# Two-layer trunk of recurrent, retention and spatial-gating branches with final normalisation

A Trainium2 kernel in Tile, and a series of changes to it. Each change is traced through the code, then its result is given.

Each of two layers normalises the residual `hT`, projects it into recurrent, retention and spatial-gating branches, adds their outputs back and applies a gated per-layer embedding. The weights listed in `plan()` arrive by DMA in its order; each is split into a high and a low FP32R part, and `mm3` adds three products per block in PSUM. `step` issues one unit of work at a time: weight prefetch, the matmuls of `pe`, delayed work from `side`, up to `n_bg` operations from `bg` and `n_lazy` from `lazy`, then the eviction. The two 512-column value projections are formed by the seven Strassen-style products of `FAST`. Dependences between instructions follow the order in which the code issues them, and a tile waits for a slot of its tag until an earlier holder has no use left.

## The inputs

The reference program's inputs, by name, type and shape:

~~~text
x: float32 [1, 512, 1024]
p: float32 [2, 1, 512, 256]
positions: int32 [1, 512]
mix_norm: float32 [2, 1024]
w_in: float32 [2, 1024, 6144]
lru_conv_w: float32 [2, 4, 768]
lru_conv_b: float32 [2, 768]
lru_w_a: float32 [2, 8, 96, 96]
lru_b_a: float32 [2, 768]
lru_w_x: float32 [2, 8, 96, 96]
lru_b_x: float32 [2, 768]
lru_lambda: float32 [2, 768]
ret_norm: float32 [2, 768]
sgu_ln_g: float32 [2, 512]
sgu_ln_b: float32 [2, 512]
sgu_w_s: float32 [2, 4, 128, 128]
sgu_b_s: float32 [2, 4, 128]
w_out: float32 [2, 2048, 1024]
ple_norm: float32 [2, 1024]
w_ple_gate: float32 [2, 1024, 1024]
w_ple_proj: float32 [2, 256, 1024]
final_norm: float32 [1024]
~~~

## The kernel

This version passes the check below.

~~~python
from collections import deque
from contextlib import ExitStack
import numpy as np
import concourse.bass as bass
import concourse.tile as tile
from concourse import mybir
from concourse._compat import with_exitstack
F32 = mybir.dt.float32
F32R = mybir.dt.float32r
I32 = mybir.dt.int32
AF = mybir.ActivationFunctionType
ALU = mybir.AluOpType
P = 128
DM, S, DEPTH = 1024, 512, 2
KD = DM // P
NH, DH = 6, 128
D_LRU, D_RET, D_SGU = 768, 768, 512
RET_DECAY = 1.0 - 2.0 ** (-5.0 - np.arange(6))
CHUNK_DECAY = [float(x) for x in RET_DECAY**128]
OFF = {"xl": 0, "gl": 768, "q": 1536, "k": 2304, "v": 3072, "gr": 3840, "u": 4608, "vs": 5120, "gs": 5632}
EPS = 1e-6
LB, NB = 96, 8
LRU_GROUPS = [(0, 1), (2, 3), (4, 5), (6, 7)]
FAST = (("W11", "x11", "X"), ("W21", "x12", "Z"), ("Ta", "u1", "Y"), ("Tc", "v2", "X"), ("Tb", "v3", "X"), ("Td", "x22", "X"), ("W22", "u4", "Y"))
FIRST = ("W11", "W21", "Ta")
RSQRT_MAGIC = 1597463007.0
ROUND = 12582912.0
V_MIX, V_PLE, V_FIN, V_CW, V_CB, V_BA, V_BX, V_LAM, V_RN = 0, 16, 32, 40, 88, 100, 116, 132, 148
V_LG, V_LB, NVEC = 160, 168, 176
LOOK = 4
WARM = 11
def plan():
    out = []
    for l in range(DEPTH):
        out += [(l, "in", OFF["xl"] + P * f, 1024) for f in range(6)]
        out += [(l, "fast", (name, c), 1024) for name, _, _ in FAST for c in range(2)]
        lg = [(l, "lg", g, 2 * LB * len(LRU_GROUPS[g])) for g in range(4)]
        for c in range(4):
            if c % 2 == 1:
                out += [lg[c // 2]]
            out += [(l, "in", OFF["u"] + P * c, 1024), (l, "in", OFF["gs"] + P * c, 1024)]
        out += [(l, "osg", 0, 1024), (l, "osg", 1, 1024), lg[2], (l, "osg", 2, 1024), (l, "osg", 3, 1024), lg[3]]
        for h in range(NH):
            if h == 4:
                out += [(l, "inv", (OFF["v"] + P * h, kh), 1024) for kh in range(2)]
            out += [(l, "in", OFF[n] + P * h, 1024) for n in ("k", "q", "gr")]
        out += [(l, "in", OFF["gl"] + P * f, 1024) for f in range(6)]
        for f in range(0, 8, 2):
            out += [(l, "oret", f, 768), (l, "oret", f + 1, 768), (l, "olru", f, 768), (l, "olru", f + 1, 768)]
        out += [(l, "p", 0, 1024)]
        for f in range(8):
            out += [(l, "gate", P * f, 1024)]
            if f % 4 == 0:
                out += [(l, "pp", f // 4, 1024)]
    return out
def blocks_of(chunk):
    l, kind, idx, n = chunk
    if kind != "fast":
        return [chunk]
    return [(l, "quad", (q, idx[1]), n) for q in {"Ta": ("W12",), "Tc": ("W22",), "Tb": ("W12", "W22"), "Td": ("W21",)}.get(idx[0], idx[:1])]
def stored():
    return list(dict.fromkeys(b for chunk in plan() for b in blocks_of(chunk)))
def rows(chunk):
    return LB if chunk[1] == "lg" else P
SLOTS = [
    {"y": range(0, 16), "uy": range(16, 32), "v": range(36, 40), "vs": range(32, 36), "xc": range(16, 20), "sgu": range(22, 30), "v45": (30, 31),
     "ret": list(range(22, 30)) + list(range(32, 36)), "lru": list(range(36, 40)) + list(range(16, 22)) + [30, 31], "p": range(32, 36)},
    {"y": range(16, 32), "uy": range(0, 16), "v": range(36, 40), "vs": range(32, 36), "xc": range(0, 4), "sgu": range(6, 14), "v45": (14, 15),
     "ret": list(range(6, 14)) + list(range(32, 36)), "lru": list(range(36, 40)) + list(range(0, 6)) + [14, 15], "p": range(0, 4)},
    {"y": range(0, 0)},
]
@with_exitstack
def trunk(ctx, tc, a):
    nc = tc.nc
    cp = ctx.enter_context(tc.tile_pool(name="cp", bufs=1))
    wp = ctx.enter_context(tc.tile_pool(name="wp", bufs=4))
    tp = ctx.enter_context(tc.tile_pool(name="tp", bufs=2))
    ps = ctx.enter_context(tc.tile_pool(name="ps", bufs=4, space=bass.MemoryType.PSUM))
    V, SC, G, T = nc.vector, nc.scalar, nc.gpsimd, nc.tensor
    def f32(t):
        return t.bitcast(F32)
    def slot_tiles(slots, name):
        return [cp.tile([P, S], F32, tag=f"a{s}", name=f"{name}{i}") for i, s in enumerate(slots)]
    def act_tiles(slots, name):
        t = [cp.tile([P, S], F32R, tag=f"a{s}", name=f"{name}{i}") for i, s in enumerate(slots)]
        return list(zip(t[0::2], t[1::2]))
    chunks = plan()
    at, offs = 0, {}
    for b in stored():
        offs[b] = at
        at += rows(b) * b[3]
    st = {"raw": 0, "cv": 0, "use": 0}
    raws, ready, sums = {}, {}, {}
    def halves(i, n):
        return [slice(0, n // 2), slice(n // 2, n)] if i < 2 else [slice(0, n)]
    def source(b):
        return a["wall"][offs[b] : offs[b] + rows(b) * b[3]].rearrange("(p c) -> p c", p=rows(b))
    def after(i):
        l, kind, idx, n = chunks[i]
        before = {"Ta": "W11", "Tc": "Ta", "Td": "Tc"}.get(idx[0]) if kind == "fast" else None
        return chunks.index((l, kind, (before, idx[1]), n)) if before else -1
    def emit_raw():
        i = st["raw"]
        l, kind, idx, n = chunks[i]
        m = rows(chunks[i])
        running = kind == "fast" and idx[0] in ("W11", "Ta", "Tc", "Td")
        if after(i) >= 0:
            r = sums[idx[1]]
        elif running:
            r = sums[idx[1]] = wp.tile([P, 1024], F32, tag="rawq", name=f"rawq{i}", bufs=2)
        else:
            r = wp.tile([P, 1024], F32, tag="raw", name=f"raw{i}")
        for k, b in enumerate(blocks_of(chunks[i])):
            if k or after(i) >= 0:
                G.dma_start(out=r, in_=source(b), accum_op=ALU.add)
            else:
                for c in halves(i, n):
                    nc.sync.dma_start(out=r[:m, c], in_=source(b)[:, c])
        raws[i] = r
        st["raw"] += 1
    def emit_cv():
        i = st["cv"]
        l, kind, idx, n = chunks[i]
        r = raws.pop(i)
        if kind == "p":
            x = act_tiles(SLOTS[l]["p"], f"p{l}_")
            for k in range(2):
                SC.copy(x[k][0], r[:, S * k : S * k + S])
                V.tensor_sub(x[k][1], r[:, S * k : S * k + S], f32(x[k][0]))
            ready[i] = x
        else:
            hi = wp.tile([P, 1024], F32R, tag="whi", name=f"whi{i}")
            lo = wp.tile([P, 1024], F32R, tag="wlo", name=f"wlo{i}")
            m = rows(chunks[i])
            for c in halves(i, n):
                if i < 2:
                    V.tensor_copy(hi[:m, c], r[:m, c])
                else:
                    SC.copy(hi[:m, c], r[:m, c])
                if kind == "in" and idx < OFF["gl"] and i > 3:
                    SC.activation(lo[:m, c], r[:m, c], AF.Copy, scale=-1.0)
                    G.dma_start(out=lo[:m, c], in_=source(chunks[i])[:, c], accum_op=ALU.add)
                else:
                    V.tensor_sub(lo[:m, c], r[:m, c], f32(hi[:m, c]))
            ready[i] = (hi, lo)
        st["cv"] += 1
    def prefetch(upto):
        while st["cv"] < min(upto, len(chunks)):
            while st["raw"] < min(st["cv"] + 3, len(chunks)) and after(st["raw"]) < st["cv"]:
                emit_raw()
            emit_cv()
    def take(l, kind, idx):
        i = st["use"]
        assert chunks[i][:3] == (l, kind, idx), (chunks[i], l, kind, idx)
        prefetch(i + 1)
        st["use"] += 1
        return ready.pop(i)
    bg = deque()
    lazy = deque()
    side = []
    def step(pe, evict=None, look=LOOK, n_bg=3, pre=None, n_lazy=1):
        prefetch(st["use"] + look)
        pe()
        for e in side:
            e[0] -= 1
        while side and side[0][0] <= 0:
            side.pop(0)[1]()
        for _ in range(min(n_bg, len(bg))):
            bg.popleft()()
        for _ in range(min(n_lazy, len(lazy))):
            lazy.popleft()()
        if pre:
            pre()
        if evict:
            evict()
    def drain():
        while bg:
            bg.popleft()()
    def mm3(out, wh, wl, xh, xl, first, last, more=False):
        T.matmul(out, wh, xh, start=first, stop=False, skip_group_check=more)
        T.matmul(out, wh, xl, start=False, stop=False, skip_group_check=more)
        T.matmul(out, wl, xh, start=False, stop=last, skip_group_check=more)
    def bank(tag="mm", bufs=4, shape=(P, S), name="acc"):
        return ps.tile(list(shape), F32, tag=tag, name=name, bufs=bufs)
    cst = cp.tile([P, 4], F32, name="cst")
    V.memset(cst[:, 0:1], float(np.float32(np.pi / 2)))
    V.memset(cst[:, 1:2], 1e-34)
    SC.activation(cst[:, 2:3], cst[:, 0:1], AF.Square)
    vec = cp.tile([P, NVEC], F32, name="vec")
    nc.scalar.dma_start(out=vec, in_=a["vecs"])
    hT = cp.tile([P, KD, S], F32, name="hT")
    for d in range(KD):
        nc.sync.dma_start(out=hT[:, d, :], in_=a["xT"][:, d, :])
        if d < 2:
            emit_raw()
    spt = tp.tile([P, S], F32, tag="r0", name="spt")
    lam, *sp_tmp = [spt[:, 2 * NB * i : 2 * NB * i + 2 * NB] for i in range(5)]
    nc.sync.dma_start(out=lam, in_=a["vecs"][:, V_LAM : V_LAM + 2 * NB])
    ident = cp.tile([P, P], F32, name="ident")
    nc.sync.dma_start(out=ident, in_=a["ident"])
    inv = cp.tile([P, 2], F32, name="inv")
    nc.sync.dma_start(out=inv, in_=a["rope_c"])
    retc = cp.tile([P, 3 * NH], F32, name="retc")
    nc.sync.dma_start(out=retc, in_=a["ret_c"])
    cosT = cp.tile([P, S], F32, name="cosT")
    sinT = cp.tile([P, S], F32, name="sinT")
    posi = cosT.bitcast(I32)
    nc.sync.dma_start(out=posi, in_=a["positions"].partition_broadcast(P))
    ones = cp.tile([P, P], F32, name="ones")
    V.memset(ones, 1.0)
    mask = cp.tile([P, P], F32, name="mask")
    G.affine_select(mask, ones, pattern=[[1, P]], compare_op=ALU.is_ge, fill=0.0, base=0, channel_multiplier=-1)
    onesr = cp.tile([P, P], F32R, name="onesr")
    V.tensor_copy(onesr, ones)
    warm = bank("o", 1, name="warm")
    for _ in range(WARM):
        T.matmul(warm[:, :P], ones, ones, start=True, stop=True)
    def ret_c(i, h):
        return retc[:, NH * i + h : NH * i + h + 1]
    def col(base, i):
        return vec[:, base + i : base + i + 1]
    def rsqrt(v, n):
        y = tp.tile([P, n], F32, tag="rs_y", name="rs_y", bufs=4)
        t = tp.tile([P, n], F32, tag="rs_t", name="rs_t", bufs=4)
        V.tensor_scalar(y.bitcast(I32), v.bitcast(I32), -0.5, RSQRT_MAGIC, op0=ALU.mult, op1=ALU.add)
        for _ in range(3):
            V.tensor_mul(t, y, y)
            V.scalar_tensor_tensor(t, t, -0.5, v, op0=ALU.mult, op1=ALU.mult)
            V.scalar_tensor_tensor(y, t, 1.5, y, op0=ALU.add, op1=ALU.mult)
        return y
    nrm = {}
    def norm_tile(d, wbase, x):
        h = hT[:, d, :]
        if x is not None:
            SC.activation(x[d][0], h, AF.Copy, scale=col(wbase, d))
            V.scalar_tensor_tensor(x[d][1], h, col(wbase, d), f32(x[d][0]), op0=ALU.mult, op1=ALU.subtract)
        norm_square(d, slice(0, S))
    def norm_square(d, c):
        n = c.stop - c.start
        sq = tp.tile([P, S], F32, tag="sq", name=f"sq{d}")
        SC.activation(sq[:, :n], hT[:, d, c], AF.Square)
        if d == 0:
            nrm["acc"] = tp.tile([P, S], F32, tag="m2", name="nacc")
            nrm["sq0"] = sq
        elif d == 1:
            V.tensor_add(nrm["acc"], nrm["sq0"], sq)
        else:
            if n < S and d == KD - 1:
                nrm["last"] = sq
            else:
                (V if d == KD - 1 else G).tensor_add(nrm["acc"][:, c], nrm["acc"][:, c], sq[:, :n])
    def norm_stat(t0=0, nt=4, diag=True):
        v = tp.tile([P, nt], F32, tag="nv", name="nv")
        if diag:
            pst = bank("st", 1, (P, 4), name="nst")
            for t in range(nt):
                T.matmul(pst[:, t : t + 1], nrm["acc"][:, P * (t0 + t) : P * (t0 + t) + P], ones[:, 0:1], start=True, stop=True)
            V.tensor_scalar(v, pst, 1.0 / DM, EPS, op0=ALU.mult, op1=ALU.add)
        else:
            pst = [bank(tag, 1, (P, 1), name="nst" + tag) for tag in ("st", "o")]
            for t in range(nt):
                T.matmul(pst[t], nrm["acc"][:, P * (t0 + t) : P * (t0 + t) + P], ones[:, 0:1], start=True, stop=False)
            for t in range(nt):
                T.matmul(pst[t], nrm["last"][:, P * t : P * t + P], ones[:, 0:1], start=False, stop=True)
            for t in range(nt):
                V.tensor_scalar(v[:, t : t + 1], pst[t], 1.0 / DM, EPS, op0=ALU.mult, op1=ALU.add)
        r = rsqrt(v, nt)
        if not diag:
            return r
        rh = tp.tile([P, 4], F32R, tag="rh", name="rh")
        rl = tp.tile([P, 4], F32R, tag="rl", name="rl")
        V.tensor_copy(rh, r)
        V.tensor_sub(rl, r, f32(rh))
        nrm["dg"] = [tp.tile([P, S], F32R, tag=t, name="n" + t, bufs=b) for t, b in (("sgm", 1), ("sq", 2))]
        for x, dg in zip((rh, rl), nrm["dg"]):
            for t in range(4):
                V.tensor_scalar(dg[:, P * t : P * t + P], ident, f32(x)[:, t : t + 1], None, op0=ALU.mult)
        nrm["r"] = r
    def norm_bcast():
        R = bank("st", 1, name="nR")
        T.matmul(R, onesr, nrm["dg"][0], start=True, stop=False)
        T.matmul(R, onesr, nrm["dg"][1], start=False, stop=True)
        nrm["R"] = tp.tile([P, S], F32, tag="R", name="R", bufs=1)
        SC.copy(nrm["R"], R)
        rn = tp.tile([P, 8], F32, tag="rn", name="rn")
        V.tensor_copy(rn[:, 0:4], nrm["r"])
        V.tensor_mul(rn[:, 4:8], nrm["r"], nrm["r"])
        nrm["rn"] = rn
    def feat_steps(l, y, kinds, evicts, look=LOOK, n_bg=3, mid=None, n_lazy=1):
        accs = []
        def pe():
            ws = [take(l, *k) for k in kinds]
            for _ in kinds:
                accs.append(bank())
            for k in range(KD):
                for acc, (wh, wl) in zip(accs, ws):
                    mm3(acc, wh[:, P * k : P * k + P], wl[:, P * k : P * k + P], *y[k], k == 0, k == KD - 1)
            if mid:
                mid()
        step(pe, lambda: [e(acc) for e, acc in zip(evicts, accs)], look=look, n_bg=n_bg, n_lazy=n_lazy)
    def tok_steps(l, y, off, evict):
        ws = []
        for th in range(2):
            accs = []
            def pe():
                if not ws:
                    ws.extend([take(l, "inv", (off, 0)), take(l, "inv", (off, 1))])
                acc = bank(shape=(P, 2, 256))
                accs.append(acc)
                for j in range(2):
                    t = slice(P * (2 * th + j), P * (2 * th + j) + P)
                    for k in range(KD):
                        wh, wl = ws[k // 4]
                        c = slice(256 * (k % 4), 256 * (k % 4) + 256)
                        mm3(acc[:, j, :], y[k][0][:, t], y[k][1][:, t], wh[:, c], wl[:, c], k == 0, k == KD - 1)
            step(pe, lambda: evict(th, accs[0]), look=LOOK if th == 0 else LOOK - 2)
    def split_to(x, src, e=None):
        SC.copy(x[0], src)
        (e or V).tensor_sub(x[1], src, f32(x[0]))
    def silu_scaled(acc, name):
        x = tp.tile([P, S], F32, tag="sg", name=f"sx{name}", bufs=3)
        V.tensor_mul(x, acc, nrm["R"])
        SC.activation(x, x, AF.Silu)
        return x
    def parts(x, bits, n):
        out = []
        for _ in range(n):
            if x == 0.0:
                break
            e = np.floor(np.log2(x))
            q = 2.0 ** (e - bits + 1)
            h = np.floor(x / q) * q
            out.append(float(h))
            x -= h
        return out
    def rope_tables():
        ang, n1, n2, tmp = slot_tiles((20, 21, 30, 31), "rope")
        big = 2 * np.pi * 2.0**14
        c1 = parts(big, 9, 5)
        c2 = parts(2 * np.pi, 9, 5)
        p2 = float(np.float32(2 * np.pi))
        def red(n, c, out=ang, x=ang):
            return lambda: V.scalar_tensor_tensor(out, n, -c, x, op0=ALU.mult, op1=ALU.add)
        def first():
            V.tensor_copy(ang, posi)
            V.tensor_scalar(ang, ang, inv[:, 0:1], None, op0=ALU.mult)
        def rnd(n, m, x=ang):
            def f():
                V.tensor_scalar(n, x, float(1.0 / m), ROUND, op0=ALU.mult, op1=ALU.add)
                V.tensor_scalar(n, n, -ROUND, None, op0=ALU.add)
            return f
        def last():
            V.tensor_scalar(ang, ang, float(np.float32(3.1415925)), -float(np.float32(3.1415925)), op0=ALU.min, op1=ALU.max)
            SC.activation(sinT, ang, AF.Sin, scale=inv[:, 1:2])
            SC.activation(n1, ang, AF.Abs)
            SC.activation(cosT, n1, AF.Sin, scale=-1.0, bias=cst[:, 0:1])
        ops = [first, rnd(n1, big), red(n1, c1[0]), red(n1, c1[1])]
        ops += [red(n1, c1[2], out=tmp), red(n1, c1[3], out=tmp, x=tmp), rnd(n2, 2 * np.pi, x=tmp), red(n2, c2[0])]
        ops += [red(n1, c1[2]), red(n2, c2[1]), red(n1, c1[3]), red(n2, c2[2]), red(n1, c1[4]), red(n2, c2[3]), red(n2, c2[4])]
        ops += [rnd(n1, 2 * np.pi), red(n1, p2), red(n1, 2 * np.pi - p2), last]
        return ops
    sp4 = cp.tile([P, 2 * NB], F32, name="sp4")
    spm8 = cp.tile([P, 2 * NB], F32, name="spm8")
    def softplus():
        e, d, s, q = sp_tmp
        V.tensor_scalar(d, lam, -1.0, None, op0=ALU.mult)
        V.tensor_tensor(e, lam, d, op=ALU.max)
        SC.activation(e, e, AF.Exp, scale=-1.0)
        V.tensor_scalar(s, e, 2.0, None, op0=ALU.add)
        V.reciprocal(s, s)
        V.tensor_mul(s, s, e)
        V.tensor_mul(q, s, s)
        V.tensor_scalar(e, q, 1.0 / 17, 1.0 / 15, op0=ALU.mult, op1=ALU.add)
        for k in (13, 11, 9, 7, 5, 3, 1):
            V.tensor_mul(e, e, q)
            V.tensor_scalar(e, e, 1.0 / k, None, op0=ALU.add)
        V.tensor_mul(e, e, s)
        V.tensor_scalar(d, d, 0.0, None, op0=ALU.max)
        V.scalar_tensor_tensor(d, e, 2.0, d, op0=ALU.mult, op1=ALU.add)
        V.tensor_scalar(sp4, d, 4.0, None, op0=ALU.mult)
        V.tensor_scalar(spm8, d, -8.0, None, op0=ALU.mult)
    y = act_tiles(SLOTS[0]["y"], "y0_")
    norm_tile(0, V_MIX, y)
    prefetch(1)
    for d in range(1, KD):
        norm_tile(d, V_MIX, y)
    def norm_finish():
        norm_stat()
        norm_bcast()
    for l in range(DEPTH):
        U = cp.tile([LB, NB, S], F32, tag="U", name="U")
        xc = {}
        def lru_split(g):
            def f():
                for b, x in zip(LRU_GROUPS[g], act_tiles(SLOTS[l]["xc"], f"xc{l}{g}_")):
                    SC.copy(x[0][:LB], U[:, b, :])
                    V.tensor_sub(x[1][:LB], U[:, b, :], f32(x[0])[:LB])
                    xc[b] = x
            return f
        uy = act_tiles(SLOTS[l]["uy"], f"uy{l}_")
        def fast_sums(j):
            z = [tp.tile([P, S], F32, tag="sq", name=f"fz{j}{i}") for i in range(2)]
            e = [tp.tile([P, 2, 256], F32, tag="m2", name=f"fe{j}{i}") for i in range(2)]
            def sums():
                for i in range(2):
                    SC.activation(z[i], hT[:, 2 * j + i, :], AF.Copy, scale=col(V_MIX + 8 * l, 2 * j + i))
                n1, n2 = slice(0, 256), slice(256, 512)
                V.tensor_sub(e[0][:, 0, :], z[0][:, n2], z[1][:, n2])
                V.tensor_sub(e[0][:, 1, :], e[0][:, 0, :], z[0][:, n1])
                V.tensor_sub(e[1][:, 0, :], z[0][:, n1], z[0][:, n2])
                V.tensor_add(e[1][:, 1, :], z[1][:, n1], e[0][:, 1, :])
            def split():
                for i in range(2):
                    split_to(uy[2 * j + i], e[i].rearrange("p a b -> p (a b)"))
            return [sums, split]
        def fast_operand(name, k, t):
            if name[0] == "x":
                x, c = y[2 * k + int(name[2]) - 1], 256 * (int(name[1]) - 1)
            else:
                i = ("u1", "v2", "v3", "u4").index(name)
                x, c = uy[2 * k + i // 2], 256 * (i % 2)
            c = slice(c + P * t, c + P * t + P)
            return x[0][:, c], x[1][:, c]
        def blocks(c):
            at = P * c
            while at < P * c + P:
                b, r = divmod(at, LB)
                n = min(LB - r, P * c + P - at)
                yield b, r, at - P * c, n
                at += n
        xs_at = slot_tiles([*SLOTS[l]["vs"], *SLOTS[l]["v"][2:]], f"xs{l}_")
        def conv(c):
            xs = xs_at[c]
            def taps():
                u = tp.tile([P, S], F32, tag="r1", name=f"xcv{c}")
                SC.activation(u, xs, AF.Identity, scale=col(V_CW, l * 24 + 18 + c), bias=col(V_CB, l * 6 + c))
                for j in range(1, 4):
                    V.scalar_tensor_tensor(u[:, j:], xs[:, : S - j], col(V_CW, l * 24 + 6 * (3 - j) + c), u[:, j:], op0=ALU.mult, op1=ALU.add)
                for b, r, r0, n in blocks(c):
                    nc.scalar.dma_start(out=U[r : r + n, b, :], in_=u[r0 : r0 + n, :])
            def f(acc):
                V.tensor_mul(xs, acc, nrm["R"])
                lazy.append(taps)
            return f
        feat_steps(l, y, [("in", 0), ("in", P)], [conv(0), conv(1)], mid=norm_finish)
        bg.extend([f for j in range(4) for f in fast_sums(j)])
        for c in range(2, 6):
            feat_steps(l, y, [("in", P * c)], [conv(c)], n_lazy=0)
            if l == 0 and c == 2:
                softplus()
        rn = nrm["rn"]
        bs = cp.tile([P, 512], F32, tag="qk", name="bs")
        ws = cp.tile([P, 4, P], F32, tag="qq", name="ws")
        bt = cp.tile([P, 512], F32, tag="qt", name="bt")
        nc.sync.dma_start(out=bs, in_=a["sgu_b_s"][l].partition_broadcast(P))
        nc.sync.dma_start(out=ws, in_=a["wsT"][l])
        G.affine_select(ws, ws, pattern=[[0, 4], [1, P]], compare_op=ALU.is_ge, fill=0.0, base=0, channel_multiplier=-1)
        vs = slot_tiles(SLOTS[l]["vs"], f"vs{l}_")
        v4 = slot_tiles(SLOTS[l]["v"], f"v{l}_")
        bst = tp.tile([P, 4, 2, 6], F32, tag="bst", name="bst", bufs=1)
        mv = tp.tile([P, 4, 2], F32, tag="mv", name="mv", bufs=1)
        def ln_stats(t):
            for c in range(2):
                V.bn_stats(bst[:, t, c, :], vs[t][:, 256 * c : 256 * c + 256])
        banks = {}
        def fast_step(name, xn, at):
            first = name in FIRST
            def pe():
                ws = [take(l, "fast", (name, c)) for c in range(2)]
                if first:
                    banks[at] = [bank("sc", 2) if at == "Z" else bank() for _ in range(2)]
                for t in range(2):
                    for k in range(4):
                        wh, wl = ws[k // 2]
                        c = slice(512 * (k % 2), 512 * (k % 2) + 512)
                        xh, xl = fast_operand(xn, k, t)
                        mm3(banks[at][t], xh, xl, wh[:, c], wl[:, c], first and k == 0, k == 3, more=not first)
            def ev():
                for t in range(2):
                    acc = banks[at][t]
                    if name == "W11":
                        SC.copy(v4[t], acc)
                    elif name == "W21":
                        V.tensor_add(v4[t], acc, v4[t])
                    elif name == "Tc":
                        SC.copy(vs[t], acc)
                    elif name == "Tb":
                        SC.copy(vs[2 + t], acc)
                        V.tensor_sub(vs[2 + t], banks["Y"][t], vs[2 + t])
                        ln_stats(2 + t)
                    elif name == "W22":
                        V.tensor_sub(vs[t], acc, vs[t])
                        ln_stats(t)
                    elif name == "Td":
                        SC.copy(v4[2 + t], acc)
            step(pe, ev)
        def ln_apply():
            for t in range(4):
                V.bn_aggr(mv[:, t, :], bst[:, t, :, :])
            vv = tp.tile([P, 4], F32, tag="nv", name="lnv")
            V.tensor_mul(vv, mv[:, :, 1], rn[:, 4:8])
            V.tensor_scalar(vv, vv, EPS, None, op0=ALU.add)
            r = rsqrt(vv, 4)
            V.tensor_mul(r, r, rn[:, 0:4])
            for t in range(4):
                V.tensor_scalar(vs[t], vs[t], mv[:, t, 0:1], r[:, t : t + 1], op0=ALU.subtract, op1=ALU.mult)
        def bias_rows():
            rs = bank("o", 1, name="rs")
            T.matmul(rs, ones, ws.rearrange("p a b -> p (a b)"), start=True, stop=True)
            for c in range(4):
                g = slice(P * c, P * c + P)
                V.scalar_tensor_tensor(bt[:, g], rs[:, g], col(V_LB, 4 * l + c), bs[:, g], op0=ALU.mult, op1=ALU.add)
        def lru_group(g):
            rts, Ts, sTs, wsg = {}, {}, {}, []
            grp = LRU_GROUPS[g]
            def gate_step(gate, b):
                accs = []
                def pe():
                    if not wsg:
                        wsg.extend(take(l, "lg", g))
                    acc = (bank("sc", 2) if gate else bank())[:LB]
                    accs.append(acc)
                    c = LB * (gate * len(grp) + b - grp[0])
                    mm3(acc, wsg[0][:LB, c : c + LB], wsg[1][:LB, c : c + LB], xc[b][0][:LB], xc[b][1][:LB], True, True)
                def ev():
                    t = tp.tile([P, S], F32, tag=f"r{gate}", name=f"rg{gate}{b}")[:LB]
                    SC.activation(t, accs[0], AF.Sigmoid, bias=col(V_BA if gate == 0 else V_BX, l * NB + b)[:LB])
                    if gate == 0:
                        rts[b] = t
                    else:
                        V.tensor_mul(U[:, b, :], U[:, b, :], t)
                step(pe, ev, look=LOOK if (gate == 0 and b == grp[0]) else LOOK - 1, n_bg=1)
            for b in grp:
                for gate in range(2):
                    gate_step(gate, b)
            def tanh_exp():
                for b in grp:
                    Ts[b] = tp.tile([P, S], F32, tag="r1", name=f"lT{b}")[:LB]
                    SC.activation(Ts[b], rts[b], AF.Tanh, scale=sp4[:LB, l * NB + b : l * NB + b + 1])
                for b in grp:
                    SC.activation(rts[b], rts[b], AF.Exp, scale=spm8[:LB, l * NB + b : l * NB + b + 1])
            def sqrts():
                for b in grp:
                    sTs[b] = tp.tile([P, S], F32, tag="sq", name=f"sT{b}")[:LB]
                    SC.activation(sTs[b], Ts[b], AF.Sqrt, bias=cst[:LB, 1:2])
            def recur(b):
                def f():
                    u, A = U[:, b, :], rts[b]
                    V.scalar_tensor_tensor(A, A, 1.0, Ts[b], op0=ALU.add, op1=ALU.mult)
                    V.tensor_scalar(A, A, -1.0, 1.0, op0=ALU.mult, op1=ALU.add)
                    V.scalar_tensor_tensor(Ts[b], A, 1.0, sTs[b], op0=ALU.add, op1=ALU.mult)
                    V.tensor_mul(u, u, Ts[b])
                    V.tensor_tensor_scan(u, A, u, 0.0, op0=ALU.mult, op1=ALU.add)
                return f
            bg.extend([tanh_exp, sqrts] + [recur(b) for b in grp])
        drain()
        bg.append(bias_rows)
        for product in FAST:
            fast_step(*product)
        ln_apply()
        if l == 0:
            lazy.extend(rope_tables())
        sm = act_tiles(SLOTS[l]["sgu"], f"sm{l}_")
        for c in range(4):
            hold = {}
            def mix():
                mx = bank("o", 1, (P, 4, P), name="mx")
                for n in range(4):
                    T.matmul(mx[:, n, :], vs[n][:, P * c : P * c + P], ws[:, c, :], start=True, stop=True)
                m1 = tp.tile([P, 4, P], F32, tag="m2", name=f"m1_{c}")
                b = bt[:, P * c : P * c + P].unsqueeze(1).to_broadcast([P, 4, P])
                V.scalar_tensor_tensor(m1, mx, col(V_LG, 4 * l + c), b, op0=ALU.mult, op1=ALU.add)
                m1 = m1.rearrange("p a b -> p (a b)")
                V.tensor_mul(m1, m1, nrm["R"])
                hold["m1"] = m1
            def u_ev(acc):
                hold["m2"] = tp.tile([P, S], F32, tag="m2", name=f"m2_{c}")
                V.tensor_mul(hold["m2"], hold["m1"], acc)
            def g_ev(acc):
                sg = silu_scaled(acc, f"s{c}")
                m2 = hold["m2"]
                def fin(c=c):
                    V.tensor_mul(m2, m2, sg)
                    split_to(sm[c], m2)
                bg.append(fin)
            if c % 2 == 1:
                drain()
                lru_group(c // 2)
            feat_steps(l, y, [("in", OFF["u"] + P * c)], [u_ev], mid=mix)
            if c % 2 == 0:
                bg.append(lru_split(c // 2))
            feat_steps(l, y, [("in", OFF["gs"] + P * c)], [g_ev])
        def sgu_out():
            for f in range(4):
                accs = []
                if f == 1:
                    bg.append(lru_split(2))
                elif f == 2:
                    drain()
                    lru_group(2)
                elif f == 3:
                    bg.append(lru_split(3))
                def pe():
                    wh, wl = take(l, "osg", f)
                    for j in range(2):
                        acc = bank()
                        accs.append(acc)
                        for k in range(4):
                            c = slice(256 * k + P * j, 256 * k + P * j + P)
                            mm3(acc, wh[:, c], wl[:, c], *sm[k], k == 0, k == 3)
                def ev():
                    for j in range(2):
                        d = 2 * f + j
                        V.tensor_add(hT[:, d, :], hT[:, d, :], accs[j])
                step(pe, ev)
        drain()
        sgu_out()
        drain()
        lru_group(3)
        while lazy:
            lazy.popleft()()
        rm = act_tiles(SLOTS[l]["ret"], f"rm{l}_")
        def values(h, n):
            if h < 4:
                return v4[n][:, P * h : P * h + P]
            return v45[n // 2].rearrange("p (a b) -> p a b", a=2)[:, n % 2, P * (h % 2) : P * (h % 2) + P]
        for h in range(NH):
            if h == 4:
                v45 = slot_tiles(SLOTS[l]["v45"], f"v45{l}_")
                tok_steps(l, y, OFF["v"] + P * h, lambda th, acc: SC.copy(v45[th].rearrange("p (a b) -> p a b", a=2), acc))
            hd = {}
            def rope_ev(nm):
                def f(acc):
                    t = cp.tile([P, S], F32, tag="qt", name=f"rt{nm}{h}")
                    o = cp.tile([P, S], F32, tag="q" + nm, name=f"{nm}{h}")
                    V.tensor_mul(t[0:64, :], acc[64:128, :], sinT[64:128, :])
                    V.tensor_mul(t[64:128, :], acc[0:64, :], sinT[0:64, :])
                    V.tensor_mul(o, acc, cosT)
                    V.tensor_add(o, o, t)
                    hd[nm] = o
                return f
            def g_ev(acc):
                hd["sg"] = silu_scaled(acc, f"r{h}")
            feat_steps(l, y, [("in", OFF["k"] + P * h)], [rope_ev("k")])
            feat_steps(l, y, [("in", OFF["q"] + P * h)], [rope_ev("q")])
            def scores(h=h, hd=hd):
                k, q = hd["k"], hd["q"]
                kf = tp.tile([P, 8], F32, tag="kf", name=f"kf{h}")
                V.tensor_scalar(kf[:, 0:4], rn[:, 4:8], ret_c(0, h), None, op0=ALU.mult)
                V.tensor_scalar(kf[:, 4:8], rn[:, 4:8], ret_c(1, h), None, op0=ALU.mult)
                b = bank("sc", 2, (P, 4, P), name="sc")
                t = bank("sc", 2, (P, 4, P), name="kt")
                s = tp.tile([P, 4, P], F32, tag="r1", name=f"s{h}")
                kn = tp.tile([P, 4, P], F32, tag="r0", name=f"kn{h}")
                for n in range(3):
                    T.transpose(t[:, n, :], k[:, P * n : P * n + P], ident)
                for n in range(4):
                    c = slice(P * n, P * n + P)
                    T.matmul(b[:, n, :], k[:, c], q[:, c], start=True, stop=True)
                for n in range(3):
                    SC.activation(kn[:, n, :], t[:, n, :], AF.Copy, scale=kf[:, 4 + n : 5 + n])
                for n in range(4):
                    V.scalar_tensor_tensor(s[:, n, :], b[:, n, :], kf[:, n : n + 1], mask, op0=ALU.mult, op1=ALU.mult)
                hd["s"], hd["kn"] = s, kn
            def states(h=h, hd=hd):
                kv = bank("st", 1, (P, 4, P), name="kv")
                st_ = tp.tile([P, 4, P], F32, tag="r1", name=f"st{h}")
                for n in range(3):
                    T.matmul(kv[:, n, :], hd["kn"][:, n, :], values(h, n), start=True, stop=True)
                for n in range(3):
                    if n == 0:
                        V.tensor_copy(st_[:, 0, :], kv[:, 0, :])
                    else:
                        V.scalar_tensor_tensor(st_[:, n, :], st_[:, n - 1, :], CHUNK_DECAY[h], kv[:, n, :], op0=ALU.mult, op1=ALU.add)
                hd["st"] = st_
            def omm(h=h, hd=hd):
                o = bank("o", 1, name="o")
                for n in range(4):
                    c = slice(P * n, P * n + P)
                    T.matmul(o[:, c], hd["s"][:, n, :], values(h, n), start=True, stop=n == 0)
                    if n:
                        T.matmul(o[:, c], hd["q"][:, c], hd["st"][:, n - 1, :], start=False, stop=True)
                of = tp.tile([P, 8], F32, tag="of", name=f"of{h}")
                V.tensor_scalar(of[:, 0:4], rn[:, 0:4], ret_c(2, h), None, op0=ALU.mult)
                V.tensor_mul(of[:, 4:8], of[:, 0:4], of[:, 0:4])
                oq = cp.tile([P, 4, P], F32, tag="qt", name="oq")
                SC.activation(oq.rearrange("p a b -> p (a b)"), o, AF.Square)
                v = tp.tile([P, 4], F32, tag="nv", name="ov")
                V.reduce_sum(v, oq, axis=mybir.AxisListType.X)
                V.scalar_tensor_tensor(v, v, 1.0 / DH, of[:, 4:8], op0=ALU.mult, op1=ALU.mult)
                V.tensor_scalar(v, v, EPS, None, op0=ALU.add)
                r = rsqrt(v, 4)
                V.tensor_mul(r, r, of[:, 0:4])
                ob = tp.tile([P, S], F32, tag="sq", name="ob")
                for t in range(4):
                    SC.activation(ob[:, P * t : P * t + P], o[:, P * t : P * t + P], AF.Copy, scale=r[:, t : t + 1])
                hd["ob"] = ob
            def otr(h=h, hd=hd):
                oT = bank("o", 1, name="oT")
                for t in range(4):
                    c = slice(P * t, P * t + P)
                    T.transpose(oT[:, c], hd["ob"][:, c], ident)
                m = tp.tile([P, S], F32, tag="m2", name=f"rm{h}")
                V.scalar_tensor_tensor(m, oT, col(V_RN, l * 6 + h), hd["sg"], op0=ALU.mult, op1=ALU.mult)
                split_to(rm[h], m)
            feat_steps(l, y, [("in", OFF["gr"] + P * h)], [g_ev])
            side.extend([[1, scores], [2, states], [3, omm], [5, otr]])
            side.sort(key=lambda e: e[0])
        ml = act_tiles(SLOTS[l]["lru"], f"ml{l}_")
        for c in range(6):
            hc = tp.tile([P, S], F32, tag="r0", name=f"hc{c}")
            for b, r, r0, n in blocks(c):
                nc.scalar.dma_start(out=hc[r0 : r0 + n, :], in_=U[r : r + n, b, :])
            def gl_ev(acc):
                sg = silu_scaled(acc, f"l{c}")
                V.tensor_mul(hc, hc, sg)
                split_to(ml[c], hc)
            feat_steps(l, y, [("in", OFF["gl"] + P * c)], [gl_ev])
        z = act_tiles(SLOTS[l]["y"], f"z{l}_")
        for f in range(0, 8, 2):
            accs = {}
            for kind, x, first in (("oret", rm, True), ("olru", ml, False)):
                for j in range(2):
                    def pe():
                        wh, wl = take(l, kind, f + j)
                        if first:
                            accs[j] = bank()
                        for k in range(6):
                            c = slice(P * k, P * k + P)
                            mm3(accs[j], wh[:, c], wl[:, c], *x[k], first and k == 0, not first and k == 5)
                    def ev():
                        if not first:
                            d = f + j
                            V.tensor_add(hT[:, d, :], hT[:, d, :], accs[j])
                            norm_tile(d, V_PLE + 8 * l, z)
                    step(pe, ev)
        last = l == DEPTH - 1
        y = None if last else act_tiles(SLOTS[l + 1]["y"], f"y{l + 1}_")
        x = take(l, "p", 0)
        wpp = None
        tails = [(f, slice(0, S)) for f in range(KD)]
        if last:
            tails = tails[:6] + [(f, slice(256 * c, 256 * c + 256)) for c in range(2) for f in (6, 7)]
        wg, fins = {}, []
        for f, tk in tails:
            n = tk.stop - tk.start
            accs = []
            def pe(f=f, tk=tk, n=n, accs=accs):
                nonlocal wpp
                if f not in wg:
                    wg[f] = take(l, "gate", P * f)
                if f % 4 == 0:
                    wpp = take(l, "pp", f // 4)
                acc, b = bank(), bank("sc", 2, name=f"pp{f}")
                accs.extend([acc[:, :n], b[:, :n]])
                wh, wl = wg[f]
                for k in range(KD):
                    c = slice(P * k, P * k + P)
                    mm3(acc[:, :n], wh[:, c], wl[:, c], z[k][0][:, tk], z[k][1][:, tk], k == 0, k == KD - 1)
                for k in range(2):
                    c = slice(S * k + P * (f % 4), S * k + P * (f % 4) + P)
                    mm3(b[:, :n], wpp[0][:, c], wpp[1][:, c], x[k][0][:, tk], x[k][1][:, tk], k == 0, k == 1)
                if f == 1:
                    norm_finish()
            def ev(f=f, tk=tk, n=n, accs=accs):
                g = tp.tile([P, S], F32, tag="sg", name=f"pg_{f}", bufs=3)[:, :n]
                h = hT[:, f, tk]
                V.tensor_mul(g, accs[0], nrm["R"][:, tk])
                SC.activation(g, g, AF.Sigmoid)
                V.tensor_mul(g, g, accs[1])
                V.tensor_add(h, h, g)
                if last:
                    norm_square(f, tk)
                    SC.activation(h, h, AF.Copy, scale=col(V_FIN, f))
                else:
                    norm_tile(f, V_MIX + 8 * (l + 1), y)
            if f == 0:
                first_ev = ev
            step(pe, None if f == 0 else ev, pre=first_ev if f == 1 else None)
            if last and f == KD - 1:
                fins.append((tk.start // P, norm_stat(tk.start // P, 2, False)))
    for t0, r in fins:
        for t in range(2):
            tok = slice(P * (t0 + t), P * (t0 + t) + P)
            for half in range(2):
                acc = bank()
                for d in range(4):
                    T.transpose(acc[:, P * d : P * d + P], hT[:, 4 * half + d, tok], ident)
                o = cp.tile([P, S], F32, tag=f"a{32 + 2 * (t0 + t) + half}", name=f"o{t0}{t}{half}")
                if half == 0 or t0 == 0:
                    SC.activation(o, acc, AF.Copy, scale=r[:, t : t + 1])
                else:
                    V.tensor_scalar(o, acc, r[:, t : t + 1], None, op0=ALU.mult)
                nc.sync.dma_start(out=a["out"][tok, S * half : S * half + S], in_=o)
def layout(inp):
    f = np.float32
    w_in, w_out = inp["w_in"], inp["w_out"]
    p = np.ascontiguousarray(inp["p"][:, 0].transpose(0, 2, 1)).reshape(DEPTH, 2, P, S)
    def kt(w, r0, n, f0, nf):
        return w[r0 : r0 + n * P, f0 : f0 + nf].reshape(n, P, nf).transpose(1, 0, 2)
    arrs = []
    for l, kind, idx, n in stored():
        if kind == "quad":
            k, f0 = int(idx[0][1]) - 1, OFF[("v", "vs")[int(idx[0][2]) - 1]]
            x = np.stack([w_in[l][P * j : P * j + P, f0 : f0 + 512] for j in (4 * idx[1] + k, 4 * idx[1] + 2 + k)], 1)
        elif kind == "p":
            x = p[l].transpose(1, 0, 2)
        elif kind == "pp":
            x = kt(inp["w_ple_proj"][l], 0, 2, 512 * idx, 512)
        elif kind == "in":
            x = kt(w_in[l], 0, 8, idx, P)
        elif kind == "inv":
            x = kt(w_in[l], 512 * idx[1], 4, idx[0], 256)
        elif kind == "lg":
            b = LRU_GROUPS[idx]
            x = np.concatenate([inp[w][l, b[0] : b[-1] + 1].transpose(1, 0, 2).reshape(LB, -1) for w in ("lru_w_a", "lru_w_x")], 1)
        elif kind == "osg":
            x = kt(w_out[l], 1536, 4, 256 * idx, 256)
        elif kind == "oret":
            x = kt(w_out[l], 768, 6, P * idx, P)
        elif kind == "olru":
            x = kt(w_out[l], 0, 6, P * idx, P)
        else:
            x = kt(inp["w_ple_gate"][l], 0, 8, idx, P)
        assert x.size == rows((l, kind)) * n
        arrs.append(x.reshape(-1))
    def cols(v):
        return v.reshape(-1, P).T
    def cols96(v):
        return np.concatenate([v.reshape(-1, LB).T, np.zeros((P - LB, v.size // LB), f)])
    vecs = np.concatenate([(cols96 if k in ("lru_b_a", "lru_b_x", "lru_lambda") else cols)(inp[k]) for k in ("mix_norm", "ple_norm", "final_norm", "lru_conv_w", "lru_conv_b", "lru_b_a", "lru_b_x", "lru_lambda", "ret_norm", "sgu_ln_g", "sgu_ln_b")], 1)
    assert vecs.shape == (P, NVEC)
    half = DH // 2
    invf = (10000.0 ** (-np.arange(half) / half)).astype(f)
    sgn = np.concatenate([np.ones(half, f), -np.ones(half, f)])
    g, at = RET_DECAY[None, :], np.arange(P)[:, None]
    ret_c = np.concatenate([g ** -(at + 1.0) * DH**-0.5, g ** (P - 1.0 - at) * DH**-0.5, g ** (at + 1.0)], 1)
    return {
        "wall": np.concatenate(arrs),
        "xT": np.ascontiguousarray(inp["x"][0].T.reshape(KD, P, S).transpose(1, 0, 2)),
        "vecs": np.ascontiguousarray(vecs),
        "positions": np.ascontiguousarray(inp["positions"][0]),
        "rope_c": np.stack([np.concatenate([invf, invf]), sgn], 1),
        "ident": np.eye(P, dtype=f),
        "ret_c": ret_c.astype(f),
        "sgu_b_s": np.ascontiguousarray(inp["sgu_b_s"].reshape(DEPTH, 512)),
        "wsT": np.ascontiguousarray(inp["sgu_w_s"].transpose(0, 3, 1, 2)),
    }
def kernel(**inputs):
    import concourse.bacc as _bacc
    from concourse.bass_utils import run_bass_kernel_spmd as _run
    nc = _bacc.Bacc("TRN2", target_bir_lowering=False, num_devices=1)
    arrays = layout({k: np.asarray(v) for k, v in inputs.items()})
    aps = {n: nc.dram_tensor(f"in_{n}", x.shape, mybir.dt.from_np(x.dtype), kind="ExternalInput").ap() for n, x in arrays.items()}
    aps["out"] = nc.dram_tensor("out_dram", (S, DM), F32, kind="ExternalOutput").ap()
    with tile.TileContext(nc) as tc:
        trunk(tc, aps)
    r = _run(nc, [{f"in_{n}": x for n, x in arrays.items()}], core_ids=[0])
    return r.results[0]["out_dram"].reshape(1, S, DM)
~~~

## The check

Each version is built for the chip and then run in the instruction-level simulator with its race detector on. The run must end, and the outputs must be finite and agree with the reference within bounds. A version can fail by a data race (a PSUM bank conflict among them), a semaphore race, a deadlock, NaN or inf, wrong values, a read of memory that it has not written, or a refusal by the build. The simulator fills memory that was never written with NaN and refuses most reads of bytes that still belong to an earlier tile. Tile gives a tile its slot at its first write; tiles of one tag take their slots in the order in which the code first writes them, while other ready work may be reordered; a deadlock over slots is found when the kernel is built.

## Change 1, to the kernel above

~~~diff
--- before.py
+++ after.py
@@ -334,10 +334,13 @@
             x -= h
         return out
     def rope_tables():
-        ang, n1, n2, tmp = slot_tiles((20, 21, 30, 31), "rope")
+        ang = tp.tile([P, S], F32, tag="m2", name="ang")
+        n1 = tp.tile([P, S], F32, tag="r0", name="n1")
+        n2 = tp.tile([P, S], F32, tag="r1", name="n2")
         big = 2 * np.pi * 2.0**14
         c1 = parts(big, 9, 5)
         c2 = parts(2 * np.pi, 9, 5)
+        tmp = tp.tile([P, S], F32, tag="m2", name="angt")
         p2 = float(np.float32(2 * np.pi))
         def red(n, c, out=ang, x=ang):
             return lambda: V.scalar_tensor_tensor(out, n, -c, x, op0=ALU.mult, op1=ALU.add)
@@ -554,10 +557,11 @@
                 return f
             bg.extend([tanh_exp, sqrts] + [recur(b) for b in grp])
         drain()
-        bg.append(bias_rows)
-        for product in FAST:
+        for product in FAST[:-1]:
             fast_step(*product)
-        ln_apply()
+        bg.extend([ln_apply, bias_rows])
+        fast_step(*FAST[-1])
+        drain()
         if l == 0:
             lazy.extend(rope_tables())
         sm = act_tiles(SLOTS[l]["sgu"], f"sm{l}_")
~~~

The change moves the rope temporaries to tags `m2`, `r0` and `r1`, and queues `ln_apply` and `bias_rows` in `bg` before the last `fast_step`. Two things are to be checked: whether `ang`, `tmp` and the `m1`/`m2` tiles of the mixing loop can share the two `m2` slots, and whether `ln_apply` is issued after every `ln_stats` call that fills `bst`.

Tag `m2` of `tp` has 2 slots, given out in the order of first writes. In the `u` step at `c == 0`, `pe()` ends with `mix`, which writes `m1`. Then one operation is popped from `lazy`: `first`, which writes `ang`. Then `u_ev` issues `V.tensor_mul(hold["m2"], hold["m1"], acc)`, which needs a third slot. `m1` is an input of that multiply, so it cannot be released before it. `ang` lives until `last`, the 19th rope operation. The 5th, `red(n1, c1[2], out=tmp)`, first writes `tmp`, which stands behind this `m2` tile in the same tag, and `n2`, rounded from `tmp`, must reduce `ang` before `last`. The `m2` tile waits for `ang`, `ang` for `tmp`, and `tmp` for the `m2` tile.

The last `fast_step` is `W22`. Its step pops `ln_apply` before the eviction that calls `ln_stats(0)` and `ln_stats(1)`, so `bst` would be read with two of its four rows unwritten. That second fault needs instructions to run; the slot circle is found while the kernel is built and is met first.

Verdict: it deadlocks.

Result: the version deadlocked.

~~~text
DeadlockException: Deadlock detected!
Tile kf2_2132 (needed by I-2133, InstTensorScalarPtr from kernel.py::653) is waiting for a slot of tag 'kf' of pool 'tp' (bufs=2); all of that tag's slots are held by kf0_1779, kf1_1951.
Tile of2_2252 (needed by I-2253, InstTensorScalarPtr from kernel.py::688) is waiting for a slot of tag 'of' of pool 'tp' (bufs=2); all of that tag's slots are held by of0_1890, of1_2071.
Tile m2_0_955 (needed by I-956, InstTensorTensor from kernel.py::582) is waiting for a slot of tag 'm2' of pool 'tp' (bufs=2); all of that tag's slots are held by ang_896, m1_0_950.
Tile mx_1169 (needed by I-1170, InstMatmult from kernel.py::573) is waiting for a slot of tag 'o' of pool 'ps' (bufs=1); all of that tag's slots are held by mx_1071.
[cut]
~~~

## Change 2, to the kernel above

This one passes the check and is taken as given; a later change starts from it.

~~~diff
--- before.py
+++ after.py
@@ -21,7 +21,7 @@
 EPS = 1e-6
 LB, NB = 96, 8
 LRU_GROUPS = [(0, 1), (2, 3), (4, 5), (6, 7)]
-FAST = (("W11", "x11", "X"), ("W21", "x12", "Z"), ("Ta", "u1", "Y"), ("Tc", "v2", "X"), ("Tb", "v3", "X"), ("Td", "x22", "X"), ("W22", "u4", "Y"))
+FAST = (("W11", "x11", "X"), ("W21", "x12", "Z"), ("Ta", "u1", "Y"), ("Tc", "v2", "X"), ("Tb", "v3", "X"), ("W22", "u4", "Y"), ("Td", "x22", "X"))
 FIRST = ("W11", "W21", "Ta")
 RSQRT_MAGIC = 1597463007.0
 ROUND = 12582912.0
@@ -286,7 +286,7 @@
         V.tensor_copy(rn[:, 0:4], nrm["r"])
         V.tensor_mul(rn[:, 4:8], nrm["r"], nrm["r"])
         nrm["rn"] = rn
-    def feat_steps(l, y, kinds, evicts, look=LOOK, n_bg=3, mid=None, n_lazy=1):
+    def feat_steps(l, y, kinds, evicts, look=LOOK, n_bg=3, mid=None):
         accs = []
         def pe():
             ws = [take(l, *k) for k in kinds]
@@ -297,7 +297,7 @@
                     mm3(acc, wh[:, P * k : P * k + P], wl[:, P * k : P * k + P], *y[k], k == 0, k == KD - 1)
             if mid:
                 mid()
-        step(pe, lambda: [e(acc) for e, acc in zip(evicts, accs)], look=look, n_bg=n_bg, n_lazy=n_lazy)
+        step(pe, lambda: [e(acc) for e, acc in zip(evicts, accs)], look=look, n_bg=n_bg)
     def tok_steps(l, y, off, evict):
         ws = []
         for th in range(2):
@@ -334,10 +334,13 @@
             x -= h
         return out
     def rope_tables():
-        ang, n1, n2, tmp = slot_tiles((20, 21, 30, 31), "rope")
+        ang = tp.tile([P, S], F32, tag="m2", name="ang")
+        n1 = tp.tile([P, S], F32, tag="r0", name="n1")
+        n2 = tp.tile([P, S], F32, tag="r1", name="n2")
         big = 2 * np.pi * 2.0**14
         c1 = parts(big, 9, 5)
         c2 = parts(2 * np.pi, 9, 5)
+        tmp = tp.tile([P, S], F32, tag="m2", name="angt")
         p2 = float(np.float32(2 * np.pi))
         def red(n, c, out=ang, x=ang):
             return lambda: V.scalar_tensor_tensor(out, n, -c, x, op0=ALU.mult, op1=ALU.add)
@@ -428,24 +431,21 @@
                 n = min(LB - r, P * c + P - at)
                 yield b, r, at - P * c, n
                 at += n
-        xs_at = slot_tiles([*SLOTS[l]["vs"], *SLOTS[l]["v"][2:]], f"xs{l}_")
         def conv(c):
-            xs = xs_at[c]
-            def taps():
+            def f(acc):
                 u = tp.tile([P, S], F32, tag="r1", name=f"xcv{c}")
+                xs = tp.tile([P, S], F32, tag="sg", name=f"xs{c}", bufs=3)
+                V.tensor_mul(xs, acc, nrm["R"])
                 SC.activation(u, xs, AF.Identity, scale=col(V_CW, l * 24 + 18 + c), bias=col(V_CB, l * 6 + c))
                 for j in range(1, 4):
                     V.scalar_tensor_tensor(u[:, j:], xs[:, : S - j], col(V_CW, l * 24 + 6 * (3 - j) + c), u[:, j:], op0=ALU.mult, op1=ALU.add)
                 for b, r, r0, n in blocks(c):
                     nc.scalar.dma_start(out=U[r : r + n, b, :], in_=u[r0 : r0 + n, :])
-            def f(acc):
-                V.tensor_mul(xs, acc, nrm["R"])
-                lazy.append(taps)
             return f
         feat_steps(l, y, [("in", 0), ("in", P)], [conv(0), conv(1)], mid=norm_finish)
         bg.extend([f for j in range(4) for f in fast_sums(j)])
         for c in range(2, 6):
-            feat_steps(l, y, [("in", P * c)], [conv(c)], n_lazy=0)
+            feat_steps(l, y, [("in", P * c)], [conv(c)])
             if l == 0 and c == 2:
                 softplus()
         rn = nrm["rn"]
@@ -468,7 +468,7 @@
             def pe():
                 ws = [take(l, "fast", (name, c)) for c in range(2)]
                 if first:
-                    banks[at] = [bank("sc", 2) if at == "Z" else bank() for _ in range(2)]
+                    banks[at] = [bank() for _ in range(2)]
                 for t in range(2):
                     for k in range(4):
                         wh, wl = ws[k // 2]
@@ -493,7 +493,7 @@
                         ln_stats(t)
                     elif name == "Td":
                         SC.copy(v4[2 + t], acc)
-            step(pe, ev)
+            step(pe, ev, n_bg=3)
         def ln_apply():
             for t in range(4):
                 V.bn_aggr(mv[:, t, :], bst[:, t, :, :])
@@ -554,12 +554,13 @@
                 return f
             bg.extend([tanh_exp, sqrts] + [recur(b) for b in grp])
         drain()
-        bg.append(bias_rows)
-        for product in FAST:
+        if l == 0:
+            bg.extend(rope_tables())
+        for product in FAST[:-1]:
             fast_step(*product)
-        ln_apply()
-        if l == 0:
-            lazy.extend(rope_tables())
+        bg.extend([ln_apply, bias_rows])
+        fast_step(*FAST[-1])
+        drain()
         sm = act_tiles(SLOTS[l]["sgu"], f"sm{l}_")
         for c in range(4):
             hold = {}
@@ -617,8 +618,6 @@
         sgu_out()
         drain()
         lru_group(3)
-        while lazy:
-            lazy.popleft()()
         rm = act_tiles(SLOTS[l]["ret"], f"rm{l}_")
         def values(h, n):
             if h < 4:
~~~

## Change 3, on top of change 2

This one passes the check and is taken as given; some later changes start from it.

~~~diff
--- before.py
+++ after.py
@@ -156,9 +156,8 @@
         st["use"] += 1
         return ready.pop(i)
     bg = deque()
-    lazy = deque()
     side = []
-    def step(pe, evict=None, look=LOOK, n_bg=3, pre=None, n_lazy=1):
+    def step(pe, evict=None, look=LOOK, n_bg=3, pre=None):
         prefetch(st["use"] + look)
         pe()
         for e in side:
@@ -167,8 +166,6 @@
             side.pop(0)[1]()
         for _ in range(min(n_bg, len(bg))):
             bg.popleft()()
-        for _ in range(min(n_lazy, len(lazy))):
-            lazy.popleft()()
         if pre:
             pre()
         if evict:
@@ -286,7 +283,7 @@
         V.tensor_copy(rn[:, 0:4], nrm["r"])
         V.tensor_mul(rn[:, 4:8], nrm["r"], nrm["r"])
         nrm["rn"] = rn
-    def feat_steps(l, y, kinds, evicts, look=LOOK, n_bg=3, mid=None):
+    def feat_steps(l, y, kinds, evicts, look=LOOK, n_bg=3, mid=None, n_lazy=1):
         accs = []
         def pe():
             ws = [take(l, *k) for k in kinds]
~~~

## Change 4, on top of change 3

~~~diff
--- before.py
+++ after.py
@@ -283,7 +283,7 @@
         V.tensor_copy(rn[:, 0:4], nrm["r"])
         V.tensor_mul(rn[:, 4:8], nrm["r"], nrm["r"])
         nrm["rn"] = rn
-    def feat_steps(l, y, kinds, evicts, look=LOOK, n_bg=3, mid=None, n_lazy=1):
+    def feat_steps(l, y, kinds, evicts, look=LOOK, n_bg=3, mid=None):
         accs = []
         def pe():
             ws = [take(l, *k) for k in kinds]
@@ -465,7 +465,7 @@
             def pe():
                 ws = [take(l, "fast", (name, c)) for c in range(2)]
                 if first:
-                    banks[at] = [bank() for _ in range(2)]
+                    banks[at] = [bank("sc", 2) if at == "Z" else bank() for _ in range(2)]
                 for t in range(2):
                     for k in range(4):
                         wh, wl = ws[k // 2]
@@ -490,7 +490,7 @@
                         ln_stats(t)
                     elif name == "Td":
                         SC.copy(v4[2 + t], acc)
-            step(pe, ev, n_bg=3)
+            step(pe, ev)
         def ln_apply():
             for t in range(4):
                 V.bn_aggr(mv[:, t, :], bst[:, t, :, :])
~~~

The change removes `n_lazy` from `feat_steps`, allocates the `Z` banks under the PSUM tag `sc` instead of `mm`, and lets `fast_step` use the default `n_bg` of `step`. Two things are to be checked: whether the two `sc` slots are free for `Z` at `W21` and released before the next `sc` tiles, and whether `bg` still drains at the rate that the rope operations and `ln_apply` need.

`Z` belongs to `W21` alone: its two banks are written in that step and read in the same step's eviction by `V.tensor_add(v4[t], acc, v4[t])`. In layer 0 they are the first `sc` tiles, and the next are the `gate` banks of `lru_group(0)`, issued after all of `FAST`. In layer 1 the `sc` tiles before them are the `pp` banks of layer 0, each read by `V.tensor_mul(g, g, accs[1])` before that layer ends. Both slots come free in each direction. `mm` then carries X and Y, 2 + 2 of its 4 slots. The tags still take 4 + 2 + 1 + 1 banks, the 8 that the Trainium skill's page "PSUM — Partial Sum Buffer" gives per partition.

`step` declares `n_bg=3`, the number that `fast_step` passed before. Six steps pop 18 of the 19 rope operations, and the seventh, `Td`, pops `last`, `ln_apply` and `bias_rows`. The rows of `bst` are filled in the evictions of `Tb`, fifth, and `W22`, sixth, so `ln_apply` is issued behind all four.

Verdict: it passes the check.

Result: the version passed the check.

## Change 5, to the kernel above

~~~diff
--- before.py
+++ after.py
@@ -334,10 +334,13 @@
             x -= h
         return out
     def rope_tables():
-        ang, n1, n2, tmp = slot_tiles((20, 21, 30, 31), "rope")
+        ang = tp.tile([P, S], F32, tag="m2", name="ang")
+        n1 = tp.tile([P, S], F32, tag="r0", name="n1")
+        n2 = tp.tile([P, S], F32, tag="r1", name="n2")
         big = 2 * np.pi * 2.0**14
         c1 = parts(big, 9, 5)
         c2 = parts(2 * np.pi, 9, 5)
+        tmp = tp.tile([P, S], F32, tag="m2", name="angt")
         p2 = float(np.float32(2 * np.pi))
         def red(n, c, out=ang, x=ang):
             return lambda: V.scalar_tensor_tensor(out, n, -c, x, op0=ALU.mult, op1=ALU.add)
~~~

The change allocates the rope temporaries `ang` and `tmp` under tag `m2`, `n1` under `r0` and `n2` under `r1`, in place of four `cp` slots. Two things are to be checked: whether `n1` and `n2` leave enough `r0` and `r1` slots for the `lru_group` tiles, and whether `ang` and `tmp` leave enough `m2` slots for `m1` and `m2` while `lazy` is being emptied.

`n1` is first written by the second rope operation, `rnd(n1, big)`, in the `gs` step of `c == 0`, and lives until `last`, the 19th, so one of two `r0` slots remains. `lru_group(0)`, called at `c == 1`, sends its two `rg0` tiles through that slot; `recur(b)` uses only its own block, so the first can be released before the second is written. `n2` takes an `r1` slot from the seventh operation on. These tags grow tight from `c == 1`, one pass after the other place is decided.

Tag `m2` has 2 slots. In the `u` step at `c == 0`, `mix` writes `m1` inside `pe()`, the pop from `lazy` runs `first`, which writes `ang`, and `u_ev` issues `V.tensor_mul(hold["m2"], hold["m1"], acc)`. This third tile finds both slots held. `m1` is an input of the same multiply. `ang` is held until `last`, which depends on `tmp` through `n2`, and the first write of `tmp`, in the fifth operation, is behind the third tile in the tag. Each waits for the other, and the schedule stops.

Verdict: it deadlocks.

Result: the version deadlocked.

~~~text
DeadlockException: Deadlock detected!
Tile kf2_2132 (needed by I-2133, InstTensorScalarPtr from kernel.py::652) is waiting for a slot of tag 'kf' of pool 'tp' (bufs=2); all of that tag's slots are held by kf0_1779, kf1_1951.
Tile of2_2252 (needed by I-2253, InstTensorScalarPtr from kernel.py::687) is waiting for a slot of tag 'of' of pool 'tp' (bufs=2); all of that tag's slots are held by of0_1890, of1_2071.
Tile m2_0_955 (needed by I-956, InstTensorTensor from kernel.py::581) is waiting for a slot of tag 'm2' of pool 'tp' (bufs=2); all of that tag's slots are held by ang_896, m1_0_950.
Tile mx_1169 (needed by I-1170, InstMatmult from kernel.py::572) is waiting for a slot of tag 'o' of pool 'ps' (bufs=1); all of that tag's slots are held by mx_1071.
[cut]
~~~

## Change 6, on top of change 3

~~~diff
--- before.py
+++ after.py
@@ -21,7 +21,7 @@
 EPS = 1e-6
 LB, NB = 96, 8
 LRU_GROUPS = [(0, 1), (2, 3), (4, 5), (6, 7)]
-FAST = (("W11", "x11", "X"), ("W21", "x12", "Z"), ("Ta", "u1", "Y"), ("Tc", "v2", "X"), ("Tb", "v3", "X"), ("W22", "u4", "Y"), ("Td", "x22", "X"))
+FAST = (("W11", "x11", "X"), ("W21", "x12", "Z"), ("Ta", "u1", "Y"), ("Tc", "v2", "X"), ("Tb", "v3", "X"), ("Td", "x22", "X"), ("W22", "u4", "Y"))
 FIRST = ("W11", "W21", "Ta")
 RSQRT_MAGIC = 1597463007.0
 ROUND = 12582912.0
@@ -283,7 +283,7 @@
         V.tensor_copy(rn[:, 0:4], nrm["r"])
         V.tensor_mul(rn[:, 4:8], nrm["r"], nrm["r"])
         nrm["rn"] = rn
-    def feat_steps(l, y, kinds, evicts, look=LOOK, n_bg=3, mid=None, n_lazy=1):
+    def feat_steps(l, y, kinds, evicts, look=LOOK, n_bg=3, mid=None):
         accs = []
         def pe():
             ws = [take(l, *k) for k in kinds]
~~~

The change places `Td` before `W22` in `FAST`, so that `W22` becomes the last `fast_step`, and removes the `n_lazy` parameter from `feat_steps`. Two things are to be checked: whether the raw weight sums for `Td` still build on those of `Tc` in the new chunk order, and whether `ln_apply`, popped from `bg`, is issued after every write of `vs` and `bst` that it reads.

`emit_raw` keeps one running tile per half, `sums[idx[1]]`, for `W11`, `Ta`, `Tc` and `Td`; `after` maps `Td` to `Tc`. In the new order `Tc`, `Tb`, `Td`, `W22`, the `Td` chunk of a half comes 4 chunks behind its `Tc`. The test `after(st["raw"]) < st["cv"]` holds the adding DMA until `Tc` has been converted. `Tb` and `W22` load into `raw` tiles of their own, so the sums are intact.

`bst` has four rows. The eviction of `Tb` calls `ln_stats(2 + t)` and fills rows 2 and 3; rows 0 and 1 are filled by `ln_stats(t)` in the eviction of `W22`, now the last `fast_step`. In layer 0 six steps pop 18 of the 19 rope operations. The `W22` step runs `pe()`, then pops `last`, `ln_apply` and `bias_rows`, and only then calls `evict()`. So `V.bn_aggr(mv[:, t, :], bst[:, t, :, :])` at `t = 0` is issued ahead of the first write of row 0, and dependences follow that order. It reads bytes of `bst` that hold no statistics.

Verdict: it reads memory that it has not written, or goes out of bounds.

Result: the version read memory that it had not written, or went out of bounds.

~~~text
RuntimeError: Attempt to read data for sbuf tensor bst_593 (id: 138) accessed memory that's uninitialized
~~~
